# MoE round ordering for the sorted experts, and table-driven release of the expert weight ring for the overflow loop

A Trainium2 kernel in raw Bass, reviewed for correctness before it was run.

## The reference

~~~python
import math
import jax, jax.numpy as jnp
from jax import lax
import numpy as np
D_MODEL = 1024
BATCH = 1
SEQ = 1024
DEPTH = 1
DEC_BATCH = 8
DEC_SEQ = 8
PAST_LEN = 512
PAGE_SIZE = 128
D_MIX = D_MODEL
D_SSM = D_MIX // 2
D_ATTN = D_MIX - D_SSM
SSM_GROUP = 16
N_SSM_GROUPS = D_SSM // SSM_GROUP
SSM_STATE = 64
DT_MIN = 1e-3
DT_MAX = 1e-1
HEAD_DIM = 64
N_HEADS = D_ATTN // HEAD_DIM
D_IN = D_SSM + 3 * D_ATTN + N_HEADS
Q_BLOCK = 128
N_EXPERTS = 64
TOP_K = 6
N_EXPERT_GROUPS = 8
TOPK_GROUPS = 4
D_EXPERT = 256
D_SHARED = 256
ROUTED_SCALE = 2.5
MOE_BLOCK = 128
EPS = 1e-6
kernel_name = 'hymba_s5_fox_moe_adaln_step'
def _rmsnorm(x, g):
    xf = x.astype(jnp.float32)
    xf = xf * lax.rsqrt(jnp.mean(xf * xf, axis=-1, keepdims=True) + EPS)
    return xf * g.astype(jnp.float32)
def _norm_modulate(x, g, shift, scale):
    h = _rmsnorm(x, g) * (1.0 + scale[:, None, :]) + shift[:, None, :]
    return h.astype(x.dtype)
def _adaln(c, w, b, n):
    mod = jax.nn.silu(c.astype(jnp.float32)) @ w.astype(jnp.float32) + b.astype(jnp.float32)
    return jnp.split(mod, n, axis=-1)
def _swiglu(x, wg, wu, wd):
    return (jax.nn.silu(x @ wg) * (x @ wu)) @ wd
def _cmul(ar, ai, br, bi):
    return ar * br - ai * bi, ar * bi + ai * br
def _scan_combine(e1, e2):
    a1r, a1i, b1r, b1i = e1
    a2r, a2i, b2r, b2i = e2
    ar, ai = _cmul(a2r, a2i, a1r, a1i)
    br, bi = _cmul(a2r, a2i, b1r, b1i)
    return ar, ai, br + b2r, bi + b2i
def _s5_scan(u, h0, lam_re, lam_im, log_step, b_re, b_im, c_re, c_im, d_skip):
    f32 = jnp.float32
    lam_re = lam_re.astype(f32)
    lam_im = lam_im.astype(f32)
    dt = jnp.exp(log_step.astype(f32))[:, None]
    mag = jnp.exp(lam_re * dt)
    a_re = mag * jnp.cos(lam_im * dt)
    a_im = mag * jnp.sin(lam_im * dt)
    den = lam_re * lam_re + lam_im * lam_im
    n_re = a_re - 1.0
    f_re = (n_re * lam_re + a_im * lam_im) / den
    f_im = (a_im * lam_re - n_re * lam_im) / den
    b_re = b_re.astype(f32)
    b_im = b_im.astype(f32)
    bb_re = f_re[..., None] * b_re - f_im[..., None] * b_im
    bb_im = f_re[..., None] * b_im + f_im[..., None] * b_re
    bu_re = jnp.einsum('blgi,gpi->blgp', u, bb_re)
    bu_im = jnp.einsum('blgi,gpi->blgp', u, bb_im)
    if h0 is not None:
        init_re, init_im = _cmul(a_re, a_im, h0[0].astype(f32), h0[1].astype(f32))
        bu_re = bu_re.at[:, 0].add(init_re)
        bu_im = bu_im.at[:, 0].add(init_im)
    A_re = jnp.broadcast_to(a_re, bu_re.shape)
    A_im = jnp.broadcast_to(a_im, bu_im.shape)
    _, _, h_re, h_im = lax.associative_scan(_scan_combine, (A_re, A_im, bu_re, bu_im), axis=1)
    y = (jnp.einsum('blgp,gip->blgi', h_re, c_re.astype(f32))
         - jnp.einsum('blgp,gip->blgi', h_im, c_im.astype(f32))
         + d_skip.astype(f32) * u)
    return y, h_re[:, -1], h_im[:, -1]
def _fox_block(q, cq, q_pos, k, v, ck, k_pos):
    s = jnp.einsum('bqhd,bkhd->bhqk', q, k).astype(jnp.float32) * (HEAD_DIM ** -0.5)
    s = s + jnp.transpose(cq, (0, 2, 1))[..., :, None] - jnp.transpose(ck, (0, 2, 1))[..., None, :]
    causal = k_pos[None, :] <= q_pos[:, None]
    s = jnp.where(causal, s, -jnp.inf)
    p = jax.nn.softmax(s, axis=-1)
    return jnp.einsum('bhqk,bkhd->bqhd', p.astype(v.dtype), v)
def _hybrid_mixer(h, past, w_in, b_fgate, lam_re, lam_im, log_step, b_re, b_im, c_re, c_im,
                  d_skip, w_glu, b_glu, g_ssm_out, g_attn_out, w_out):
    Bn, L, _ = h.shape
    f32 = jnp.float32
    proj = h @ w_in
    u = proj[..., :D_SSM]
    q = proj[..., D_SSM:D_SSM + D_ATTN].reshape(Bn, L, N_HEADS, HEAD_DIM)
    k = proj[..., D_SSM + D_ATTN:D_SSM + 2 * D_ATTN].reshape(Bn, L, N_HEADS, HEAD_DIM)
    v = proj[..., D_SSM + 2 * D_ATTN:D_SSM + 3 * D_ATTN].reshape(Bn, L, N_HEADS, HEAD_DIM)
    fg = proj[..., D_SSM + 3 * D_ATTN:]
    logf = jax.nn.log_sigmoid(fg.astype(f32) + b_fgate.astype(f32))
    ug = u.astype(f32).reshape(Bn, L, N_SSM_GROUPS, SSM_GROUP)
    h0 = None if past is None else (past[0], past[1])
    y_ssm, hr, hi = _s5_scan(ug, h0, lam_re, lam_im, log_step, b_re, b_im, c_re, c_im, d_skip)
    y_ssm = jax.nn.gelu(y_ssm.reshape(Bn, L, D_SSM))
    y_ssm = y_ssm * jax.nn.sigmoid(y_ssm @ w_glu.astype(f32) + b_glu.astype(f32))
    if past is None:
        c_all = jnp.cumsum(logf, axis=1)
        nb = L // Q_BLOCK
        k_pos = jnp.arange(L, dtype=jnp.int32)
        qb = q.reshape(Bn, nb, Q_BLOCK, N_HEADS, HEAD_DIM).swapaxes(0, 1)
        cqb = c_all.reshape(Bn, nb, Q_BLOCK, N_HEADS).swapaxes(0, 1)
        pb = k_pos.reshape(nb, Q_BLOCK)
        o = lax.map(lambda a: _fox_block(a[0], a[1], a[2], k, v, c_all, k_pos), (qb, cqb, pb))
        o = o.swapaxes(0, 1).reshape(Bn, L, D_ATTN)
    else:
        k_past, v_past, logf_past = past[2], past[3], past[4]
        n_past = k_past.shape[1]
        k_all = jnp.concatenate([k_past.astype(k.dtype), k], axis=1)
        v_all = jnp.concatenate([v_past.astype(v.dtype), v], axis=1)
        c_all = jnp.cumsum(jnp.concatenate([logf_past.astype(f32), logf], axis=1), axis=1)
        k_pos = jnp.arange(n_past + L, dtype=jnp.int32)
        o = _fox_block(q, c_all[:, n_past:], k_pos[n_past:], k_all, v_all, c_all, k_pos)
        o = o.reshape(Bn, L, D_ATTN)
    merged = jnp.concatenate([_rmsnorm(y_ssm, g_ssm_out), _rmsnorm(o, g_attn_out)], axis=-1)
    out = merged.astype(h.dtype) @ w_out
    return out, (k, v, logf, hr, hi)
def _grouped_experts(x2, idx, wts, w_eg, w_eu, w_ed):
    T, Dm = x2.shape
    K = idx.shape[1]
    E = w_eg.shape[0]
    M = MOE_BLOCK
    A = T * K
    e_flat = idx.reshape(-1).astype(jnp.int32)
    tok_flat = jnp.arange(A, dtype=jnp.int32) // K
    order = jnp.argsort(e_flat, stable=True)
    e_sorted = e_flat[order]
    counts = jnp.bincount(e_flat, length=E).astype(jnp.int32)
    padded = ((counts + M - 1) // M) * M
    pad_end = jnp.cumsum(padded)
    pad_start = pad_end - padded
    start = jnp.cumsum(counts) - counts
    rank = jnp.arange(A, dtype=jnp.int32) - start[e_sorted]
    dest_sorted = pad_start[e_sorted] + rank
    n_rows = (-(-A // M)) * M + E * M
    n_blocks = n_rows // M
    src_tok = jnp.full((n_rows,), T, jnp.int32).at[dest_sorted].set(tok_flat[order])
    x_pad = jnp.concatenate([x2, jnp.zeros((1, Dm), x2.dtype)], axis=0)
    block_start = jnp.arange(n_blocks, dtype=jnp.int32) * M
    block_e = jnp.minimum(jnp.searchsorted(pad_end, block_start, side='right'), E - 1)
    xb = x_pad[src_tok].reshape(n_blocks, M, Dm)
    def run(a):
        xblk, e = a
        return _swiglu(xblk, w_eg[e], w_eu[e], w_ed[e])
    yb = lax.map(run, (xb, block_e)).reshape(n_rows, Dm)
    dest_flat = jnp.zeros((A,), jnp.int32).at[order].set(dest_sorted)
    y = (yb[dest_flat].reshape(T, K, Dm).astype(jnp.float32) * wts[..., None]).sum(axis=1)
    return y.astype(x2.dtype)
def _moe_ffn(h, w_router, router_bias, w_eg, w_eu, w_ed, w_sg, w_su, w_sd):
    Bn, L, Dm = h.shape
    x2 = h.reshape(-1, Dm)
    T = x2.shape[0]
    scores = jax.nn.sigmoid((x2 @ w_router).astype(jnp.float32))
    biased = scores + router_bias.astype(jnp.float32)
    per_group = N_EXPERTS // N_EXPERT_GROUPS
    grp_score = lax.top_k(biased.reshape(T, N_EXPERT_GROUPS, per_group), 2)[0].sum(-1)
    _, top_grp = lax.top_k(grp_score, TOPK_GROUPS)
    grp_mask = jax.nn.one_hot(top_grp, N_EXPERT_GROUPS, dtype=jnp.float32).sum(1) > 0
    expert_mask = jnp.repeat(grp_mask, per_group, axis=1)
    _, idx = lax.top_k(jnp.where(expert_mask, biased, -jnp.inf), TOP_K)
    w = jnp.take_along_axis(scores, idx, axis=1)
    w = w / jnp.sum(w, axis=-1, keepdims=True) * ROUTED_SCALE
    routed = _grouped_experts(x2, idx, w, w_eg, w_eu, w_ed)
    shared = _swiglu(x2, w_sg, w_su, w_sd)
    return (routed + shared).reshape(Bn, L, Dm)
def _block(x, c, past, w_ada, b_ada, g_norm1, w_in, b_fgate, lam_re, lam_im, log_step,
           b_re, b_im, c_re, c_im, d_skip, w_glu, b_glu, g_ssm_out, g_attn_out, w_out,
           g_norm2, w_router, router_bias, w_eg, w_eu, w_ed, w_sg, w_su, w_sd):
    sh1, sc1, gt1, sh2, sc2, gt2 = _adaln(c, w_ada, b_ada, 6)
    h = _norm_modulate(x, g_norm1, sh1, sc1)
    mix, state = _hybrid_mixer(h, past, w_in, b_fgate, lam_re, lam_im, log_step, b_re, b_im,
                               c_re, c_im, d_skip, w_glu, b_glu, g_ssm_out, g_attn_out, w_out)
    x = x + (gt1[:, None, :] * mix.astype(jnp.float32)).astype(x.dtype)
    h = _norm_modulate(x, g_norm2, sh2, sc2)
    ff = _moe_ffn(h, w_router, router_bias, w_eg, w_eu, w_ed, w_sg, w_su, w_sd)
    x = x + (gt2[:, None, :] * ff.astype(jnp.float32)).astype(x.dtype)
    return x, state
def setup_inputs(seed: int = 0) -> dict:
    key = jax.random.key(seed)
    keys = iter(jax.random.split(key, 48))
    f32 = jnp.float32
    D = D_MODEL
    def normal(shape, scale=1.0):
        return scale * jax.random.normal(next(keys), shape, f32)
    def gain(shape):
        return 1.0 + normal(shape, 0.05)
    n_pages = PAST_LEN // PAGE_SIZE
    n_used = DEC_BATCH * n_pages
    n_phys = n_used + n_used // 4
    page_table = jax.random.permutation(next(keys), n_phys)[:n_used].reshape(DEC_BATCH, n_pages).astype(jnp.int32)
    x_prompt = normal((BATCH, SEQ, D))
    x_sample = normal((DEC_BATCH, DEC_SEQ, D))
    c_prompt = normal((BATCH, D))
    c_sample = normal((DEC_BATCH, D))
    cache_k = normal((DEPTH, n_phys, PAGE_SIZE, N_HEADS, HEAD_DIM))
    cache_v = normal((DEPTH, n_phys, PAGE_SIZE, N_HEADS, HEAD_DIM))
    cache_logf = jax.nn.log_sigmoid(4.5 + normal((DEPTH, n_phys, PAGE_SIZE, N_HEADS)))
    state_ssm_re = normal((DEPTH, DEC_BATCH, N_SSM_GROUPS, SSM_STATE), 0.3)
    state_ssm_im = normal((DEPTH, DEC_BATCH, N_SSM_GROUPS, SSM_STATE), 0.3)
    w_ada = normal((DEPTH, D, 6 * D), 0.5 * D ** -0.5)
    b_ada = normal((DEPTH, 6 * D), 0.02)
    g_norm1 = gain((DEPTH, D))
    w_in = jnp.concatenate([normal((DEPTH, D, D_SSM + 3 * D_ATTN), D ** -0.5),
                            normal((DEPTH, D, N_HEADS), 0.3 * D ** -0.5)], axis=-1)
    b_fgate = jax.random.uniform(next(keys), (DEPTH, N_HEADS), f32, 3.0, 6.0)
    ssm_lambda_re = -0.5 + normal((DEPTH, N_SSM_GROUPS, SSM_STATE), 0.01)
    ssm_lambda_im = math.pi * jnp.arange(SSM_STATE, dtype=f32)[None, None, :] + normal((DEPTH, N_SSM_GROUPS, SSM_STATE), 0.01)
    ssm_log_step = jax.random.uniform(next(keys), (DEPTH, N_SSM_GROUPS), f32, math.log(DT_MIN), math.log(DT_MAX))
    ssm_b_re = normal((DEPTH, N_SSM_GROUPS, SSM_STATE, SSM_GROUP), (2 * SSM_GROUP) ** -0.5)
    ssm_b_im = normal((DEPTH, N_SSM_GROUPS, SSM_STATE, SSM_GROUP), (2 * SSM_GROUP) ** -0.5)
    ssm_c_re = normal((DEPTH, N_SSM_GROUPS, SSM_GROUP, SSM_STATE), (2 * SSM_STATE) ** -0.5)
    ssm_c_im = normal((DEPTH, N_SSM_GROUPS, SSM_GROUP, SSM_STATE), (2 * SSM_STATE) ** -0.5)
    ssm_d = normal((DEPTH, N_SSM_GROUPS, SSM_GROUP))
    w_glu = normal((DEPTH, D_SSM, D_SSM), D_SSM ** -0.5)
    b_glu = normal((DEPTH, D_SSM), 0.02)
    g_ssm_out = gain((DEPTH, D_SSM))
    g_attn_out = gain((DEPTH, D_ATTN))
    w_out = normal((DEPTH, D_MIX, D), D_MIX ** -0.5)
    g_norm2 = gain((DEPTH, D))
    w_router = normal((DEPTH, D, N_EXPERTS), D ** -0.5)
    router_bias = normal((DEPTH, N_EXPERTS), 0.01)
    w_exp_gate = normal((DEPTH, N_EXPERTS, D, D_EXPERT), D ** -0.5)
    w_exp_up = normal((DEPTH, N_EXPERTS, D, D_EXPERT), D ** -0.5)
    w_exp_down = normal((DEPTH, N_EXPERTS, D_EXPERT, D), D_EXPERT ** -0.5)
    w_sh_gate = normal((DEPTH, D, D_SHARED), D ** -0.5)
    w_sh_up = normal((DEPTH, D, D_SHARED), D ** -0.5)
    w_sh_down = normal((DEPTH, D_SHARED, D), D_SHARED ** -0.5)
    g_final = gain((D,))
    w_ada_final = normal((D, 2 * D), 0.5 * D ** -0.5)
    b_ada_final = normal((2 * D,), 0.02)
    return {'x_prompt': x_prompt, 'x_sample': x_sample, 'c_prompt': c_prompt, 'c_sample': c_sample,
            'cache_k': cache_k, 'cache_v': cache_v, 'cache_logf': cache_logf,
            'state_ssm_re': state_ssm_re, 'state_ssm_im': state_ssm_im, 'page_table': page_table,
            'w_ada': w_ada, 'b_ada': b_ada, 'g_norm1': g_norm1, 'w_in': w_in, 'b_fgate': b_fgate,
            'ssm_lambda_re': ssm_lambda_re, 'ssm_lambda_im': ssm_lambda_im, 'ssm_log_step': ssm_log_step,
            'ssm_b_re': ssm_b_re, 'ssm_b_im': ssm_b_im, 'ssm_c_re': ssm_c_re, 'ssm_c_im': ssm_c_im,
            'ssm_d': ssm_d, 'w_glu': w_glu, 'b_glu': b_glu, 'g_ssm_out': g_ssm_out,
            'g_attn_out': g_attn_out, 'w_out': w_out, 'g_norm2': g_norm2, 'w_router': w_router,
            'router_bias': router_bias, 'w_exp_gate': w_exp_gate, 'w_exp_up': w_exp_up,
            'w_exp_down': w_exp_down, 'w_sh_gate': w_sh_gate, 'w_sh_up': w_sh_up,
            'w_sh_down': w_sh_down, 'g_final': g_final, 'w_ada_final': w_ada_final,
            'b_ada_final': b_ada_final}
def reference(x_prompt, x_sample, c_prompt, c_sample, cache_k, cache_v, cache_logf,
              state_ssm_re, state_ssm_im, page_table, w_ada, b_ada, g_norm1, w_in, b_fgate,
              ssm_lambda_re, ssm_lambda_im, ssm_log_step, ssm_b_re, ssm_b_im, ssm_c_re, ssm_c_im,
              ssm_d, w_glu, b_glu, g_ssm_out, g_attn_out, w_out, g_norm2, w_router, router_bias,
              w_exp_gate, w_exp_up, w_exp_down, w_sh_gate, w_sh_up, w_sh_down, g_final,
              w_ada_final, b_ada_final):
    n_seq, n_pages = page_table.shape
    n_past = n_pages * PAGE_SIZE
    xp, xs = x_prompt, x_sample
    kp, vp, lfp, srp, sip = [], [], [], [], []
    ks, vs, lfs, srs, sis = [], [], [], [], []
    for l in range(DEPTH):
        lp = dict(w_ada=w_ada[l], b_ada=b_ada[l], g_norm1=g_norm1[l], w_in=w_in[l],
                  b_fgate=b_fgate[l], lam_re=ssm_lambda_re[l], lam_im=ssm_lambda_im[l],
                  log_step=ssm_log_step[l], b_re=ssm_b_re[l], b_im=ssm_b_im[l],
                  c_re=ssm_c_re[l], c_im=ssm_c_im[l], d_skip=ssm_d[l], w_glu=w_glu[l],
                  b_glu=b_glu[l], g_ssm_out=g_ssm_out[l], g_attn_out=g_attn_out[l],
                  w_out=w_out[l], g_norm2=g_norm2[l], w_router=w_router[l],
                  router_bias=router_bias[l], w_eg=w_exp_gate[l], w_eu=w_exp_up[l],
                  w_ed=w_exp_down[l], w_sg=w_sh_gate[l], w_su=w_sh_up[l], w_sd=w_sh_down[l])
        k_past = cache_k[l][page_table].reshape(n_seq, n_past, N_HEADS, HEAD_DIM)
        v_past = cache_v[l][page_table].reshape(n_seq, n_past, N_HEADS, HEAD_DIM)
        logf_past = cache_logf[l][page_table].reshape(n_seq, n_past, N_HEADS)
        past = (state_ssm_re[l], state_ssm_im[l], k_past, v_past, logf_past)
        xp, st_p = _block(xp, c_prompt, None, **lp)
        xs, st_s = _block(xs, c_sample, past, **lp)
        kp.append(st_p[0]); vp.append(st_p[1]); lfp.append(st_p[2]); srp.append(st_p[3]); sip.append(st_p[4])
        ks.append(st_s[0]); vs.append(st_s[1]); lfs.append(st_s[2]); srs.append(st_s[3]); sis.append(st_s[4])
    shp, scp = _adaln(c_prompt, w_ada_final, b_ada_final, 2)
    shs, scs = _adaln(c_sample, w_ada_final, b_ada_final, 2)
    y_prompt = _norm_modulate(xp, g_final, shp, scp)
    y_sample = _norm_modulate(xs, g_final, shs, scs)
    return (y_prompt, y_sample, jnp.stack(kp), jnp.stack(vp), jnp.stack(lfp), jnp.stack(srp), jnp.stack(sip),
            jnp.stack(ks), jnp.stack(vs), jnp.stack(lfs), jnp.stack(srs), jnp.stack(sis))
_drawn_inputs = setup_inputs
def setup_inputs(seed=0):
    import zlib
    import numpy as np
    out = dict(_drawn_inputs(seed))
    spreads = {}
    factors = {'ssm_lambda_re': 3.723, 'b_glu': 6.293}
    for name, (base, spread) in spreads.items():
        noise = np.random.default_rng([zlib.crc32(name.encode()), seed]).standard_normal(out[name].shape)
        drawn = base * np.exp(spread * noise) if base else spread * noise
        out[name] = __import__('jax').numpy.asarray(drawn.astype(out[name].dtype))
    for name, factor in factors.items():
        out[name] = (out[name] * factor).astype(out[name].dtype)
    return out
~~~

## The kernel before

This version passed the check below.

Parts that the change does not touch are left out, as marked.

~~~python
from contextlib import ExitStack
import numpy as np
import concourse.bass as bass
from concourse import mybir
ALU = mybir.AluOpType
ACT = mybir.ActivationFunctionType
F32 = mybir.dt.float32
BF16 = mybir.dt.bfloat16
I32 = mybir.dt.int32
AX = mybir.AxisListType
P = 128
D = 1024
KD = D // P
SEQ = 1024
CH = 8
NC_ = SEQ // CH
NSEQ = 8
NS = NSEQ * CH
T = SEQ + NS
NT = 9
H = 8
DH = 64
DA = H * DH
KA = DA // P
G = 32
GP = G // 2
GI = 16
NST = 64
PAGES = 4
PAGE = 128
PAST = PAGES * PAGE
E = 64
TOPK = 6
TOPG = 4
FE = 256
SCALE_ROUTED = 2.5
EPS = 1e-6
NM = 9
NADG = 4
KPER = 2
NPIECE = 4
NEG = -1e30
MAGIC = 12582912.0
MAXPAIR = (T * TOPK // P + E + 1) // 2
RING = 4
MAXBLK = 128
LANE = 32
CAPS = (10, 9, 9, 8, 8, 7) + (6,) * 5 + (5,) * 11 + (4,) * 8 + (3,) * 16 + (2,) * 14 + (1,) * 4
TWO_PI = 2.0 * np.pi
C1 = 6.28125
C2 = TWO_PI - C1
PI_SAFE = 3.1415925
IN_COLS = DA + 3 * DA + H
def rows(t):
    return P if t < 8 else NS
def sorted_rounds():
    left = {m: [r for r in range(E) if CAPS[r] % 4 == m] for m in range(4)}
    items = [[r] for r in left[0]]
    while left[1] and left[3]:
        items.append([left[3].pop(0), left[1].pop()] if CAPS[left[3][0]] > 4 else [left[1].pop(0), left[3].pop()])
    for m in (1, 2):
        while len(left[m]) > 1:
            items.append([left[m].pop(0), left[m].pop()])
    assert not (left[1] + left[2] + left[3]) and sum(CAPS) % 4 == 0
    length = lambda it: -(-sum(CAPS[r] for r in it) // 4)
    order, rounds, ahead = [], [], 0
    while items:
        it = min(items, key=lambda it: (abs(ahead + length(it) - len(it) - 1), len(it) if len(order) % 2 else -len(it), CAPS[it[0]]))
        items.remove(it)
        ahead += length(it) - len(it)
        a, cap_a = len(order), CAPS[it[0]]
        order += it
        rounds += [[(0, 4, a, 4 * i)] for i in range(cap_a // 4)]
        if len(it) == 2:
            n, m = cap_a % 4, CAPS[it[1]] % 4
            low, high = (n, a, cap_a - n), (m, a + 1, 0)
            if n < m:
                low, high = high, low
            rounds.append([(0, low[0], *low[1:]), (low[0], n + m, *high[1:])])
            rounds += [[(0, 4, a + 1, m + 4 * i)] for i in range(CAPS[it[1]] // 4)]
    return order, rounds
ORDER, ROUNDS = sorted_rounds()
NR = len(ROUNDS)
LAST_ROUND = [max(b for b, gs in enumerate(ROUNDS) if any(g[2] == k for g in gs)) for k in range(E)]
assert NR % 2 == 0 and LAST_ROUND[E - RING] <= NR - 2
def col_tiles(b):
    gs = ROUNDS[b]
    if len(gs) == 1 or gs[0][1] == 2 and gs[1][1] == 4:
        return [g[:3] for g in gs]
    return [(lane, lane + 1, g[2]) for g in gs for lane in range(g[0], g[1])]
class Slots:
    def __init__(self, filled, drained):
        self.filled, self.drained = filled, drained
        self.count = [0] * len(filled)
        self.use = {}
    def fill(self, pe, key, s):
        if self.count[s]:
            pe.wait_ge(self.drained[s], self.count[s])
        self.count[s] += 1
        self.use[key] = (s, self.count[s])
    def full(self, ins, key):
        ins.then_inc(self.filled[self.use[key][0]], 1)
    def wait_full(self, eng, key):
        s, n = self.use[key]
        eng.wait_ge(self.filled[s], n)
    def empty(self, ins, key):
        ins.then_inc(self.drained[self.use[key][0]], 1)
    def wait_empty(self, eng, key):
        s, n = self.use[key]
        eng.wait_ge(self.drained[s], n)
def hymba_program(nc, ap, out):
    ctx = ExitStack()
    with ctx:
        def sem(name):
            return ctx.enter_context(nc.semaphore(name))
        arena_t = ctx.enter_context(nc.sbuf_tensor("arena", [P, 48928], F32))
        tail_t = ctx.enter_context(nc.sbuf_tensor("tail", [P, 4280], F32))
        psum = ctx.enter_context(nc.psum_tensor("psum", [P, 8, 512], F32))
        h2_dram = nc.dram_tensor("h2_rows", (T, D), F32, kind="Internal").ap()
        y_dram = nc.dram_tensor("moe_rows", (2 * (T + P), D), F32, kind="Internal").ap()
        def arena(at, *shape, dt=F32, parts=P):
            n = int(np.prod(shape))
            v = arena_t[0:parts, at:at + (n if dt != BF16 else (n + 1) // 2)]
            if dt != F32:
                v = v.bitcast(dt)
            names = "abcd"[:len(shape)]
            if len(shape) > 1:
                v = v.rearrange(f"p ({' '.join(names)}) -> p {' '.join(names)}", **dict(zip(names[1:], shape[1:])))
            return v
        tail_at = [0]
        def small(*shape, dt=F32, parts=P):
            n = int(np.prod(shape))
            n4 = n if dt != BF16 else (n + 1) // 2
            at = tail_at[0]
            tail_at[0] += n4
            assert tail_at[0] <= 4280, tail_at
            v = tail_t[0:parts, at:at + n4]
            if dt != F32:
                v = v.bitcast(dt)
            names = "abcd"[:len(shape)]
            if len(shape) > 1:
                v = v.rearrange(f"p ({' '.join(names)}) -> p {' '.join(names)}", **dict(zip(names[1:], shape[1:])))
            return v
        slot = [psum[:, 0:2, :].rearrange("p a b -> p (a b)"), psum[:, 2:4, :].rearrange("p a b -> p (a b)")] + [psum[:, b, :] for b in range(4, 8)]
        slots = Slots([sem(f"slot_filled{i}") for i in range(6)], [sem(f"slot_drained{i}") for i in range(6)])
        ident = small(P)
        iota_row = small(P)
        iota_part = small(1)
        ones_col = small(1)
# ... lines 150 to 162 left out
        U = arena(8704, G, NC_ + NSEQ)
        Hp = arena(13056, 2, GP, NC_ + 1)
        w_u = arena(17184, KD, 512)
        S = arena(17184, 2, GP, NC_ + NSEQ)
        u = arena(21536, G, CH, GI)
        Ksb = arena(21536, G, P, parts=GI)
        pw = arena(21536, 2, GP, 9)
        pwr = arena(21824, 2, GP, 8)
# ... lines 171 to 174 left out
        BP = arena(25632, 2, GP, 8, GI)
        u8 = arena(25632, G, CH, GI, parts=NSEQ)
        CP = arena(29728, 2, GP, 9, GI)
        BS = arena(34336, GP, 2, 2, NST)
        M = arena(38432, G, P)
# ... lines 180 to 224 left out
        head_mask = arena(47712, DA, parts=NS)
        o_masked = arena(48224, DA, parts=NS)
        lf_pages = x_buf.rearrange("p a b -> p (a b)")[:, 0:256].rearrange("p (j n) -> p j n", j=PAGES)
        lf_s = x_buf.rearrange("p a b -> p (a b)")[0:NS, 256:776]
# ... lines 229 to 243 left out
        a8 = small(2, GP)
        b_fg = small(1, parts=H)
        rstd_y = small(NT)
        pages_t = small(NSEQ * PAGES, parts=1).bitcast(I32)
        y = arena(21536, CH, G, GI)
        y8 = arena(25632, CH, G, GI, parts=NSEQ)
        sq_junk = arena(13056, D)
        fin_out = arena(47648, 2, 2 * P)
        sig = arena(45600, 2, 512)
        lf_b = x_buf.rearrange("p a b -> p (a b)")[0:H, 0:T]
        lf_c = arena(39200, T, parts=H)
        lf_tok = arena(40288, NT * H)
        c_tok = arena(40432, CH * H)
# ... lines 257 to 262 left out
        sh_d = arena(17152, 2, D)
        ring = arena(4096, RING, 3, KD * FE)
        x_rows = arena(0, 2, D)
        xTs = arena(2048, 2, KD, P)
# ... lines 267 to 276 left out
        sort8 = arena(37216, NT, 8, 8)
        sel_b = arena(37792, NT, E, dt=BF16)
        g_score = arena(38080, NT, 8)
        g_left = arena(38152, NT, 8)
        top8 = arena(38224, NT, 8)
        cnt = arena(38296, E)
        nblk = arena(38360, E)
        ends = arena(38424, E)
        below = arena(38488, E)
        r_bias = arena(38552, E)
        blk_expert = arena(38616, 1)
        blk_base = arena(38617, 1)
        blk_tmp = arena(38618, 1)
        pad_row = arena(38619, 1)
        denom = arena(38620, NT)
        n_pairs_t = arena(38629, 1, parts=1).bitcast(I32)
        slot_cols = arena(38716, 2, 5)
        slot_v = arena(38636, 3)
        g_idx = arena(38644, 2).bitcast(I32)
        s_idx = arena(38646, 2).bitcast(I32)
        blk_rank = arena(38832, 2, 2, NT)
        tok_cols = arena(38736, 2, NT, 10, dt=BF16)
        onehot = arena(28672, 2, NT, P, dt=BF16)
        xb = x_buf.rearrange("p a b -> p (a b)")
        tok_all = xb[:, 0:1440].bitcast(BF16).rearrange("p (t e c) -> p t e c", t=NT, e=E)
        base_t = xb[:, 1440:1568]
        expert_i = xb[0:1, 1568:1696].bitcast(I32)
        sorted_i = arena(35488, E, parts=1).bitcast(I32)
        cap_row = arena(35552, E)
        key_row = arena(35616, E)
        key_col = arena(35680, 1)
        rank_col = arena(35681, 1)
        cap_col = arena(35682, 1)
        rank_is = arena(35684, E, dt=BF16)
        expert_id = arena(35716, P, dt=BF16)
        row_off = arena(35780, 4)
        row_all = arena(36064, NR + MAXBLK)
        w_all = arena(36264, NR + MAXBLK)
        hTs = xb[:, 1696:1952].rearrange("p (k c) -> p k c", k=2)
        y_zero_src = arena(30720, D)
        y_zero = y_zero_src
        fin_rows = arena(21536, 6, D)
        y_rows = arena(4352, NT, D)
        y_rows2 = [arena(13568 + D * t, D) if t < 5 else arena(27680 + D * (t - 5), D) for t in range(NT)]
        sq_junk2 = y_buf[:, 0, :]
        CHUNKS = [(0, 512), (512, 1024), (1024, T)]
        ATT = [(i, h) for h in range(H) for i in range(8)]
        N_PACK = 45
        N_PHYS = ap["cache_k"].shape[1]
        GLU_TILES = (range(0, 8), range(8, 9), range(0))
        CB_AT = 3
        def pt_keys(it):
            return range(0, ATT[it][0] + 1, 4)
        def groups_of(q):
            return range(8 * (q // 2) + q % 2, 8 * (q // 2 + 1), 2)
        def y_tile(t):
            return y[:, t].rearrange("p g i -> p (g i)")
        def square_y(act, i):
            n, m = divmod(i, KA)
            c0, c1 = CHUNKS[n]
            act.wait_ge(ys_ready, i + 1)
            if n and m == 0:
                slots.wait_full(act, ("SS", n - 1))
            act.activation(sq[:, m, 0:c1 - c0], ysT[:, m, c0:c1], ACT.Square).then_inc(sq_ready, 1)
        ld = {n: sem(f"ld_{n}") for n in ("pack", "step", "cond", "bc", "wu", "wglu", "wq", "wout", "router", "fgate")}
        ld_ada = [sem("ld_ada0"), sem("ld_ada1")]
        ld_x = [sem("ld_x0"), sem("ld_x1")]
        ld_res = sem("ld_res")
        ld_page = [sem("ld_page0"), sem("ld_page1")]
        ld_vpage = [sem("ld_vpage0"), sem("ld_vpage1")]
        y_scaled = sem("y_scaled")
        ld_lfp = sem("ld_lfp")
        ld_pt = sem("ld_pt")
# ... lines 350 to 394 left out
        (ones_set, fg_exp, ss_root, smp_pool, gate_ready, rows_stored, o_done, o_sq, x1_ready, x1_sq, xn2_ready, rstd2_ready, h2_ready, scores_ready,
         sh_gu_out, sh_h, ys2_ready, routed, blocks_ready, table_ready, shared_stored, ld_rb, ld_shared, idx_mm, turned, gu_done,
         ht_turned, down_done, onehot_ready, idx_read, xt_copied, h_done, ht_copied, y_act, y_dve, scatter_done, idx_done, g_done,
         rank_step, slot_step, row_step, pool_tick, scattered, routed_done, rows_ready, x2_ready, x2_sq, y_out_ready, pad_scores, cols_ready) = (sem(n) for n in (
            "ones_set fg_exp ss_root smp_pool gate_ready rows_stored o_done o_sq x1_ready x1_sq xn2_ready rstd2_ready h2_ready scores_ready "
# ... lines 400 to 433 left out
        def _(pe):
# ... lines 435 to 837 left out
            def weights_of(b, par, pair, s_, n):
                if isinstance(b, int) and b < NR:
                    for k in sorted({g[2] for g in ROUNDS[b]}):
                        pe.wait_ge(s_[k % RING], n * (k // RING + 1))
                    return [(lo * LANE, hi * LANE, RING - 1 - k % RING) for lo, hi, k in col_tiles(b)]
                pe.wait_ge(s_[par], pair * n + n * (E // RING + 1))
                return [(0, P, RING - 1 - par)]
            def gate_up(b, par, pair=0):
# ... lines 846 to 853 left out
            def down(b, par, pair=0):
# ... lines 855 to 858 left out
                for n in range(2):
                    for k in range(2):
                        for lo, hi, at in tiles:
                            ins = pe.matmul(slot[1][lo:hi, n * 512:(n + 1) * 512], hTs[:, k, lo:hi], ring[:, at, 2, k * D + n * 512:k * D + (n + 1) * 512], start=(k == 0), stop=(k == 1))
                ins.then_inc(down_done, 1)
            def turn_h(b, par):
                pe.wait_ge(h_done, b + 3)
# ... lines 866 to 883 left out
            with pe.Fori(0, n_pairs) as j:
                for par in range(2):
                    round_(j * 2 + (NR + par), par, j + (NR // 2 + 2), j, j + par)
            pe.wait_ge(y_act, n_pairs * 2 + (NR + 1))
            pe.wait_ge(y_dve, n_pairs * 2 + (NR + 1))
            pe.wait_ge(xt_copied, n_pairs * 2 + (NR + 3))
            pe.sem_inc(down_done, 2)
            pe.wait_ge(cols_ready, 1)
# ... lines 892 to 899 left out
        def _(dve):
            full, empty = slots.wait_full, slots.empty
            tt, ts, stt, cp = dve.tensor_tensor, dve.tensor_scalar, dve.scalar_tensor_tensor, dve.tensor_copy
            def cmul(dr, di, ar, ai, br, bi, t, sign=1):
                dlink(tt(t, ai, bi, ALU.mult))
                dlink(tt(dr, ar, br, ALU.mult))
# ... lines 906 to 1036 left out
            dve.sem_inc(k_ready, 1)
            def modulate(key, t, src, dst_of, scale, shift):
                full(dve, key)
                if t < 8:
# ... lines 1041 to 1228 left out
            dve.sem_inc(gate_ready, 1)
            slots.wait_empty(dve, ("O", len(ATT) - 1))
            slots.wait_empty(dve, ("O", len(ATT) - 2))
            dve.sem_inc(o_done, 1)
            dve.wait_ge(o_sq, NT)
# ... lines 1234 to 1260 left out
            for t in range(NT):
                modulate(("X2", t), t, slot[0], lambda k, t_=t: h2T[:, k, t_ * P:t_ * P + rows(t_)], a2, lambda k: mod_t[:, 24 + k])
            dlink(dve.memset(y_zero_src, 0.0))
            dve.sem_inc(routed, 1)
# ... lines 1265 to 1301 left out
            dlink(dve.reciprocal(denom, denom))
            dlink(tt(scores, scores, denom.unsqueeze(2).to_broadcast([P, NT, E]), ALU.mult))
            dlink(ts(scores, scores, SCALE_ROUTED, None, ALU.mult))
            dlink(cp(tok_all[:, :, :, 0], iota_part.unsqueeze(1).to_broadcast([P, NT, E])))
            dlink(ts(tok_all[:, :, :, 0], tok_all[:, :, :, 0], 1.0, None, ALU.add))
            dlink(cp(tok_all[:, :, :, 1], iota_row[:, 0:NT].unsqueeze(2).to_broadcast([P, NT, E])))
            dlink(cp(tok_all[:, :, :, 2], scores))
            dlink(tt(scores, scores, tok_all[:, :, :, 2], ALU.subtract))
            dlink(cp(tok_all[:, :, :, 3], scores))
            dlink(tt(scores, scores, tok_all[:, :, :, 3], ALU.subtract))
            dlink(cp(tok_all[:, :, :, 4], scores))
            full(dve, "RK")
            rk = slot[0][:, 0:NT * E].rearrange("p (t e) -> p t e", t=NT)
            empty(tt(rank, rk, sel_f, ALU.mult), "RK")
            slots.wait_empty(dve, "RK")
            dlink(ts(sel_f, sel_f, -1.0, None, ALU.add))
            dlink(tt(rank, rank, sel_f, ALU.add))
            full(dve, "CN")
            empty(cp(cnt, slot[5][:, 0:E]), "CN")
            slots.wait_empty(dve, "CN")
            dlink(stt(key_row, cnt, 64.0, iota_row[:, 0:E], ALU.mult, ALU.subtract))
            dlink(tt(below[0:E, :], key_row[0:E, :], ident[0:E, 0:E], ALU.mult))
            dlink(dve.tensor_reduce(key_col[0:E, :], below[0:E, :], AX.X, ALU.add))
            dlink(ts(below[0:E, :], key_row[0:E, :], key_col[0:E, 0:1], None, ALU.is_gt))
            dlink(dve.tensor_reduce(rank_col[0:E, :], below[0:E, :], AX.X, ALU.add))
            cp(expert_id[0:E, :], iota_part[0:E, :].to_broadcast([E, P]))
            ts(rank_is[0:E, :], iota_row[0:E, 0:E], rank_col[0:E, 0:1], None, ALU.is_equal)
            dlink(dve.memset(cap_col[0:E, :], 1.0))
            for c in range(2, CAPS[0] + 1):
                dlink(stt(cap_col[0:E, :], rank_col[0:E, :], float(sum(cap >= c for cap in CAPS)), cap_col[0:E, :], ALU.is_lt, ALU.add))
            dve.sem_inc(blocks_ready, 1)
            full(dve, "PM")
            dlink(cp(sorted_i, slot[5][0:1, 0:E]))
            empty(cp(cap_row, slot[5][:, E:2 * E]), "PM")
            slots.wait_empty(dve, "PM")
            dve.sem_inc(table_ready, 1)
            dlink(stt(cnt, cap_row, -float(LANE), cnt, ALU.mult, ALU.add))
            dlink(ts(nblk, cnt, 0.0, None, ALU.is_gt))
            for i in range(1, NT):
                dlink(stt(nblk, cnt, float(P * i), nblk, ALU.is_gt, ALU.add))
            dlink(dve.tensor_tensor_scan(ends, ones_col.to_broadcast([P, E]), nblk, 0.0, ALU.mult, ALU.add))
            dlink(ts(below, ends, iota_part[:, 0:1], None, ALU.is_le))
            dlink(dve.tensor_reduce(blk_expert, below, AX.X, ALU.add))
            dlink(tt(below, below, nblk, ALU.mult))
            dlink(dve.tensor_reduce(blk_base, below, AX.X, ALU.add))
            dlink(tt(blk_base, iota_part, blk_base, ALU.subtract))
            dlink(ts(blk_base, blk_base, float(P), None, ALU.mult))
            dlink(ts(blk_expert, blk_expert, float(E - 1), None, ALU.min))
            dlink(ts(below, iota_row[:, 0:E], blk_expert[:, 0:1], None, ALU.is_equal))
            dlink(tt(below, below, cap_row, ALU.mult))
            dlink(dve.tensor_reduce(blk_tmp, below, AX.X, ALU.add))
            dlink(stt(blk_base, blk_tmp, float(LANE), blk_base, ALU.mult, ALU.add))
            dlink(ts(blk_tmp, iota_part, ends[:, E - 1:E], 65536.0, ALU.is_ge, ALU.mult))
            dlink(tt(blk_base, blk_base, blk_tmp, ALU.add))
            dlink(ts(blk_tmp, ends[:, E - 1:E], 0.5, 0.25, ALU.mult, ALU.add))
            dlink(ts(blk_tmp, blk_tmp, MAGIC, -MAGIC, ALU.add, ALU.add))
            dlink(ts(blk_tmp, blk_tmp, 1.0, None, ALU.max))
            dlink(cp(n_pairs_t, blk_tmp[0:1, :]))
            dve.sem_inc(blocks_ready, 1)
            full(dve, "BT")
            dlink(cp(base_t, slot[1][:, 0:P]))
            empty(cp(expert_i, slot[1][0:1, P:2 * P]), "BT")
            slots.wait_empty(dve, "BT")
            for lane in range(4):
                dlink(ts(row_off[:, lane:lane + 1], iota_part, float(LANE * lane) if lane else 1e9, float(T + P), ALU.is_ge, ALU.mult))
            dlink(ts(pad_row, iota_part, float(T), None, ALU.add))
            dve.sem_inc(table_ready, 3)
            for s_, n in ((idx_read, 1), (h_done, 2), (ht_copied, 1), (y_dve, 1)):
                dve.sem_inc(s_, n)
            n_pairs = dve.value_load(n_pairs_t[0:1, 0:1], min_val=1, max_val=MAXPAIR)
            loop_step = [0]
            def rlink(ins, s_, val):
                ins.then_inc(s_, 1)
                dve.wait_ge(s_, val)
            groups_before = [sum(len(gs) for gs in ROUNDS[:b]) for b in range(NR + 1)]
            def rank_rows(b, par, blk=None):
                if blk is None:
                    dve.wait_ge(idx_mm, b + 1)
                    for g, (lo, hi, k, unit) in enumerate(ROUNDS[b]):
                        e = dve.value_load(sorted_i[0:1, ORDER[k]:ORDER[k] + 1], min_val=0, max_val=E - 1)
                        ts(blk_rank[:, par, g], rank[:, :, bass.ds(e, 1)].rearrange("p t e -> p (t e)"), float(LANE * (lo - unit)), None, ALU.add).then_inc(rank_step, 1)
                        cp(tok_cols[:, par, :, 5 * g:5 * g + 5], tok_all[:, :, bass.ds(e, 1), :].rearrange("p t a c -> p t (a c)"))
                    dve.wait_ge(rank_step, groups_before[b + 1])
                    for g, (lo, hi, k, unit) in enumerate(ROUNDS[b]):
                        w = (hi - lo) * LANE
                        ins = tt(onehot[:, par, :, lo * LANE:hi * LANE], iota_row[:, lo * LANE:hi * LANE].unsqueeze(1).to_broadcast([P, NT, w]), blk_rank[:, par, g].unsqueeze(2).to_broadcast([P, NT, w]), ALU.is_equal)
                    ins.then_inc(onehot_ready, 1)
                    return
                e = dve.value_load(expert_i[0:1, bass.ds(blk, 1)], min_val=0, max_val=E - 1)
                dve.wait_ge(idx_mm, b + 1)
                rlink(ts(blk_rank[:, par, 0], rank[:, :, bass.ds(e, 1)].rearrange("p t e -> p (t e)"), base_t[:, bass.ds(blk, 1)], None, ALU.subtract), rank_step, blk + (groups_before[NR] + 1))
                cp(tok_cols[:, par, :, 0:5], tok_all[:, :, bass.ds(e, 1), :].rearrange("p t a c -> p t (a c)"))
                tt(onehot[:, par], iota_row.unsqueeze(1).to_broadcast([P, NT, P]), blk_rank[:, par, 0].unsqueeze(2).to_broadcast([P, NT, P]), ALU.is_equal).then_inc(onehot_ready, 1)
            def slot_index(b, par):
                dve.wait_ge(idx_mm, b + 3)
                gs = ROUNDS[b] if isinstance(b, int) and b < NR else [(0, 4, 0, 0)]
                for g, (lo, hi, k, unit) in enumerate(gs):
                    ins = cp(slot_cols[lo * LANE:hi * LANE, par], slot[5][lo * LANE:hi * LANE, 5 * g:5 * g + 5])
                rlink(ins, idx_read, b + 2)
                dve.wait_ge(turned, b + 1)
                i0 = b * 5
                rlink(ts(slot_v[:, 0:1], slot_cols[:, par, 0:1], 1.0, None, ALU.min), slot_step, i0 + 1)
                rlink(stt(slot_v[:, 1:2], slot_cols[:, par, 1:2], float(P), slot_cols[:, par, 0:1], ALU.mult, ALU.add), slot_step, i0 + 2)
                rlink(tt(slot_v[:, 1:2], slot_v[:, 1:2], slot_v[:, 0:1], ALU.subtract), slot_step, i0 + 3)
                cp(g_idx[:, par:par + 1], slot_v[:, 1:2])
                rlink(ts(slot_v[:, 0:1], slot_v[:, 0:1], -1.0, 1.0, ALU.mult, ALU.add), slot_step, i0 + 4)
                at = slice(b, b + 1) if isinstance(b, int) else bass.ds(b, 1)
                stt(row_all[:, at], slot_v[:, 0:1], pad_row[:, 0:1], slot_v[:, 1:2], ALU.mult, ALU.add)
                rlink(tt(slot_v[:, 2:3], slot_cols[:, par, 2:3], slot_cols[:, par, 3:4], ALU.add), slot_step, i0 + 5)
                tt(w_all[:, at], slot_v[:, 2:3], slot_cols[:, par, 4:5], ALU.add).then_inc(idx_done, 1)
            def hidden(b, par):
                dve.wait_ge(g_done, b + 1)
                dve.wait_ge(ht_turned, b + 1)
                by_f = lambda a: a.rearrange("r (p k) -> r p k", k=2)
                tt(h_row[:, par, :].rearrange("r (k p) -> r p k", k=2), by_f(e_g[:, par, :]), by_f(slot[2 + par][:, FE:2 * FE]), ALU.mult).then_inc(h_done, 1)
            def hidden_out(b):
                dve.wait_ge(ht_turned, b + 3)
                dve.wait_ge(down_done, b + 2)
                cp(hTs.rearrange("p k c -> p (k c)"), slot[4][:, 0:2 * P]).then_inc(ht_copied, 1)
            rank_rows(0, 0)
# ... lines 1422 to 1431 left out
            dve.wait_ge(shared_stored, 1)
            def round_(b, par, ahead=None):
                at = slice(b, b + 1) if isinstance(b, int) else bass.ds(b, 1)
                mixed = ROUNDS[b][0][1] % 4 if isinstance(b, int) and b < NR else 0
# ... lines 1436 to 1438 left out
                rlink(ts(s_idx[:, par:par + 1], row_all[:, at], row_off[:, mixed:mixed + 1], None, ALU.add), row_step, b + 1)
                dve.wait_ge(down_done, b + 3)
                ts(y_buf[:, par, 512:D], slot[1][:, 512:D], w_all[:, at], None, ALU.mult).then_inc(y_dve, 1)
                hidden_out(b + 1)
# ... lines 1443 to 1446 left out
            with dve.Fori(0, n_pairs) as j:
                for par in range(2):
                    round_(j * 2 + (NR + par), par, j * 2 + (par + 5))
            dve.wait_ge(down_done, n_pairs * 2 + (NR + 2))
            for q, src in enumerate((mod_t[:, 40:48, 1:NM], af[:, :, 1:NM], mod_t[:, 48:56, 1:NM])):
                dlink(cp(fin_s_cols[:, q].rearrange("p k (b s) -> p k b s", b=NSEQ), src.unsqueeze(3).to_broadcast([P, KD, NSEQ, CH])))
# ... lines 1453 to 1472 left out
        def _(act):
# ... lines 1474 to 1483 left out
            def mod_out(g):
                full(act, ("ADT", g))
                for j in range(4):
                    for i in range(4):
                        c = 16 * g + 4 * j + i
                        last = i == 3 and j == 3
                        ins = f(mod_t[:, c, :], slot[4 + g % 2][:, i * P + 32 * j:i * P + 32 * j + NM], ACT.Identity, bias=pack_t[:, c:c + 1])
                        ins.then_inc(slots.drained[4 + g % 2] if last else act_step, 1)
                        if not last:
                            steps["act"] += 1
# ... lines 1494 to 1713 left out
            def round_(b, par):
                at = slice(b, b + 1) if isinstance(b, int) else bass.ds(b, 1)
                gate(b + 1, 1 - par)
                rows_turned(b + 2, par)
                act.wait_ge(down_done, b + 3)
                act.wait_ge(scatter_done, b + 1)
                act.wait_ge(idx_done, b + 1)
# ... lines 1721 to 1746 left out
        def _(pool):
            plink(pool.memset(cs_t, 0.0))
            plink(pool.memset(ident, 0.0))
            pool.affine_select(out=ident, in_=ident, compare_op=ALU.not_equal, fill=1.0, base=0, pattern=[[-1, P]], channel_multiplier=1).then_inc(consts, 1)
            pool.iota(iota_row, pattern=[[1, P]], base=0, channel_multiplier=0, allow_small_or_imprecise_dtypes=True).then_inc(consts, 1)
            pool.iota(iota_part, pattern=[[0, 1]], base=0, channel_multiplier=1, allow_small_or_imprecise_dtypes=True).then_inc(consts, 1)
            plink(pool.memset(ones_col, 1.0))
# ... lines 1754 to 1779 left out
            plink(pool.affine_select(out=v3, in_=v3, compare_op=ALU.is_ge, fill=0.0, base=CH - 1, pattern=[[CH, H], [0, DH]], channel_multiplier=-1))
            slots.wait_full(pool, ("O", len(ATT) - 1))
            plink(pool.memset(q_bd[:, :, :, :], 0.0))
            pool.sem_inc(smp_pool, 1)
# ... lines 1784 to 1800 left out
            def gather(b, par):
                pool.wait_ge(idx_done, b + 1)
                pool.wait_ge(turned, b + 1)
                pool.sem_inc(pool_tick, 1)
                pool.indirect_dma_start(x_rows[:, par, :], None, h2_dram, bass.IndirectOffsetOnAxis(ap=g_idx[:, par:par + 1], axis=0)).then_inc(gathered[par], 16)
            gather(0, 0)
            gather(1, 1)
# ... lines 1808 to 1830 left out
        def _(sp):
# ... lines 1832 to 1848 left out
            for name, n in (("b_ada", 48), ("b_ada_final", 16), ("g_norm1", 8), ("g_norm2", 8), ("g_final", 8), ("b_glu", 4), ("g_ssm_out", 4), ("g_attn_out", 4)):
                dma(pack[at:at + n, :], vec(ap[name], name not in ("b_ada_final", "g_final"))).then_inc(ld["pack"], 16)
                at += n
            dma(pack2[0:16, :], ap["ssm_lambda_re"].rearrange("l (g a) n -> (l g) (a n)", a=2)).then_inc(ld["pack"], 16)
# ... lines 1853 to 1915 left out
            for b in range(NSEQ):
                for j in range(PAGES):
                    i = b * PAGES + j
                    pg = sp.value_load(pages_t[0:1, i:i + 1], min_val=0, max_val=N_PHYS - 1)
                    dma(lf_pages[:, j, b * H:(b + 1) * H], ap["cache_logf"][0, bass.ds(pg, 1)].rearrange("a p h -> (a p) h")).then_inc(ld_lfp, 16)
                dma(lf_s[b * H:(b + 1) * H, PAST:PAST + CH], lf[:, SEQ + b * CH:SEQ + (b + 1) * CH]).then_inc(lf_moved, 16)
            def load_pages(b, dst, src, done):
                for j in range(PAGES):
                    i = b * PAGES + j
                    pg = sp.value_load(pages_t[0:1, i:i + 1], min_val=0, max_val=N_PHYS - 1)
                    dma(dst[:, b % 2, j, :], ap[src][0, bass.ds(pg, 1)].rearrange("a p h d -> (a p) (h d)")).then_inc(done[b % 2], 16)
            for b in range(NSEQ):
                if b >= 2:
# ... lines 1929 to 1962 left out
            sp.wait_ge(routed, 1)
            dma(y_dram[T:, :].rearrange("(a p) d -> p a d", p=E), y_zero[0:E, :].unsqueeze(1).to_broadcast([E, (T + 2 * P) // E, D])).then_inc(stored_h2[1], 16)
            for t in range(NT - 1):
                sp.wait_ge(ys2_ready, t + 1)
                store(sp, y_dram[t * P:t * P + rows(t), :], y_buf[0:rows(t), t % 2, :], stored_ys[t % 2])
            eg = ap["w_exp_gate"][0].rearrange("e (p k) n -> e p (k n)", p=P)
            eu = ap["w_exp_up"][0].rearrange("e (p k) n -> e p (k n)", p=P)
            ed = ap["w_exp_down"][0].rearrange("e (p k) n -> e p (k n)", p=P)
            def load_expert(e, q):
                dst = ring[:, RING - 1 - q]
                for i, w_e in enumerate((eg, eu, ed)):
                    dma(dst[:, i, :], w_e[bass.ds(e, 1)].rearrange("a p n -> (a p) n")).then_inc(ld_gu[q] if i < 2 else ld_down[q], 16)
            def load_sorted(k):
                e = sp.value_load(sorted_i[0:1, ORDER[k]:ORDER[k] + 1], min_val=0, max_val=E - 1)
                if k >= RING:
                    sp.wait_ge(down_done, 2 + LAST_ROUND[k - RING] + 1)
                load_expert(e, k % RING)
            sp.wait_ge(table_ready, 1)
            slots.wait_full(sp, ("W", NT - 1, 1))
            load_sorted(0)
            t = NT - 1
            sp.wait_ge(ys2_ready, NT)
            store(sp, y_dram[t * P:t * P + rows(t), :], y_buf[0:rows(t), t % 2, :], stored_ys[t % 2])
            for k in range(1, RING):
                load_sorted(k)
            sp.wait_ge(stored_ys[0], 80)
            sp.wait_ge(stored_ys[1], 64)
            sp.wait_ge(stored_h2[1], 80)
            sp.sem_inc(shared_stored, 1)
            for k in range(RING, E):
                load_sorted(k)
            sp.wait_ge(table_ready, 4)
            n_pairs = sp.value_load(n_pairs_t[0:1, 0:1], min_val=1, max_val=MAXPAIR)
            with sp.Fori(0, n_pairs) as j:
                for q in range(2):
                    e = sp.value_load(expert_i[0:1, bass.ds(j * 2 + q, 1)], min_val=0, max_val=E - 1)
                    sp.wait_ge(down_done, j * 2 + (NR + q + 1))
                    load_expert(e, q)
            sp.sem_inc(ld_gu[0], 32)
            sp.wait_ge(routed_done, 1)
            for t in range(NT):
                dma(y_rows[0:rows(t), t, :], y_dram[t * P:t * P + rows(t), :]).then_inc(ld_y[t], 16)
                dma(y_rows2[t][0:rows(t), :], y_dram[T + P + t * P:T + P + t * P + rows(t), :]).then_inc(ld_y[t], 16)
            for t in range(NT):
                sp.wait_ge(y_out_ready, t + 1)
                dst = out["y_prompt"][0].rearrange("(c t) d -> t c d", t=CH)[t] if t < 8 else out["y_sample"].rearrange("b s d -> (b s) d")
                store(sp, dst, x1[0:rows(t), t, :])
            sp.wait_ge(stored, n_stored[0])
            sp.wait_ge(stored_k[0], 80)
            sp.wait_ge(stored_k[1], 64)
_INS = ['x_prompt', 'x_sample', 'c_prompt', 'c_sample', 'cache_k', 'cache_v', 'cache_logf', 'state_ssm_re', 'state_ssm_im', 'page_table',
        'w_ada', 'b_ada', 'g_norm1', 'w_in', 'b_fgate', 'ssm_lambda_re', 'ssm_lambda_im', 'ssm_log_step', 'ssm_b_re', 'ssm_b_im',
        'ssm_c_re', 'ssm_c_im', 'ssm_d', 'w_glu', 'b_glu', 'g_ssm_out', 'g_attn_out', 'w_out', 'g_norm2', 'w_router', 'router_bias',
        'w_exp_gate', 'w_exp_up', 'w_exp_down', 'w_sh_gate', 'w_sh_up', 'w_sh_down', 'g_final', 'w_ada_final', 'b_ada_final']
_OUTS = [('y_prompt', (1, SEQ, D)), ('y_sample', (NSEQ, CH, D)),
         ('k_prompt', (1, 1, SEQ, H, DH)), ('v_prompt', (1, 1, SEQ, H, DH)), ('logf_prompt', (1, 1, SEQ, H)),
         ('ssm_re_prompt', (1, 1, G, NST)), ('ssm_im_prompt', (1, 1, G, NST)),
         ('k_sample', (1, NSEQ, CH, H, DH)), ('v_sample', (1, NSEQ, CH, H, DH)), ('logf_sample', (1, NSEQ, CH, H)),
         ('ssm_re_sample', (1, NSEQ, G, NST)), ('ssm_im_sample', (1, NSEQ, G, NST))]
def kernel(**inputs):
    import numpy as _np
    import concourse.bacc as _bacc
    from concourse import mybir as _mybir
    from concourse.bass_utils import run_bass_kernel_spmd as _run
    nc = _bacc.Bacc("TRN2", target_bir_lowering=False, num_devices=1)
    arrays, ap, out = {}, {}, {}
    for name in _INS:
        a = _np.ascontiguousarray(inputs[name])
        arrays[f"in_{name}"] = a
        ap[name] = nc.dram_tensor(f"in_{name}", a.shape, _mybir.dt.from_np(a.dtype), kind="ExternalInput").ap()
    for name, shape in _OUTS:
        out[name] = nc.dram_tensor(f"out_{name}", shape, _mybir.dt.float32, kind="ExternalOutput").ap()
    hymba_program(nc, ap, out)
# ... lines 2036 to 2038 left out
~~~

## The change

The change reorders the static expert rounds: short, even and long items are spread evenly, and the single experts that need two rounds go last, so weight loads stay level with compute. Because those last experts leave two of the four ring slots idle, the overflow loop's first two weight loads can start earlier. A small integer table, `release_i`, gives the `down_done` value that each overflow load must wait for: the last sorted use of its slot for the first two, and the old formula for the rest.

~~~diff
--- before.py
+++ after.py
@@ -62,13 +62,16 @@
         while len(left[m]) > 1:
             items.append([left[m].pop(0), left[m].pop()])
     assert not (left[1] + left[2] + left[3]) and sum(CAPS) % 4 == 0
     length = lambda it: -(-sum(CAPS[r] for r in it) // 4)
-    order, rounds, ahead = [], [], 0
-    while items:
-        it = min(items, key=lambda it: (abs(ahead + length(it) - len(it) - 1), len(it) if len(order) % 2 else -len(it), CAPS[it[0]]))
-        items.remove(it)
-        ahead += length(it) - len(it)
+    last = [it for it in items if len(it) < length(it) and len(it) == 1]
+    rest = [it for it in items if it not in last]
+    spread = []
+    for sign, shift in ((1, 0.2), (-1, 0.7), (0, 0.5)):
+        same = [it for it in rest if (length(it) > len(it)) - (length(it) < len(it)) == sign]
+        spread += [((i + shift) / len(same), it) for i, it in enumerate(same)]
+    order, rounds = [], []
+    for it in [it for _, it in sorted(spread)] + last:
         a, cap_a = len(order), CAPS[it[0]]
         order += it
         rounds += [[(0, 4, a, 4 * i)] for i in range(cap_a // 4)]
         if len(it) == 2:
@@ -81,9 +84,9 @@
     return order, rounds
 ORDER, ROUNDS = sorted_rounds()
 NR = len(ROUNDS)
 LAST_ROUND = [max(b for b, gs in enumerate(ROUNDS) if any(g[2] == k for g in gs)) for k in range(E)]
-assert NR % 2 == 0 and LAST_ROUND[E - RING] <= NR - 2
+assert NR % 2 == 0 and LAST_ROUND[E - RING] <= NR - 2 and LAST_ROUND[E - RING + 1] <= NR - 1
 def col_tiles(b):
     gs = ROUNDS[b]
     if len(gs) == 1 or gs[0][1] == 2 and gs[1][1] == 4:
         return [g[:3] for g in gs]
@@ -309,8 +312,10 @@
         cap_col = arena(35682, 1)
         rank_is = arena(35684, E, dt=BF16)
         expert_id = arena(35716, P, dt=BF16)
         row_off = arena(35780, 4)
+        release_f = arena(35784, P, parts=1)
+        release_i = arena(35912, P, parts=1).bitcast(I32)
         row_all = arena(36064, NR + MAXBLK)
         w_all = arena(36264, NR + MAXBLK)
         hTs = xb[:, 1696:1952].rearrange("p (k c) -> p k c", k=2)
         y_zero_src = arena(30720, D)
@@ -1334,8 +1339,13 @@
             dlink(cp(sorted_i, slot[5][0:1, 0:E]))
             empty(cp(cap_row, slot[5][:, E:2 * E]), "PM")
             slots.wait_empty(dve, "PM")
             dve.sem_inc(table_ready, 1)
+            dlink(ts(release_f, iota_row[0:1, :], float(NR + 1), None, ALU.add))
+            for q in range(2):
+                ins = dve.memset(release_f[:, q:q + 1], float(LAST_ROUND[E - RING + q] + 3))
+            dlink(ins)
+            dlink(cp(release_i, release_f))
             dlink(stt(cnt, cap_row, -float(LANE), cnt, ALU.mult, ALU.add))
             dlink(ts(nblk, cnt, 0.0, None, ALU.is_gt))
             for i in range(1, NT):
                 dlink(stt(nblk, cnt, float(P * i), nblk, ALU.is_gt, ALU.add))
@@ -1995,9 +2005,10 @@
             n_pairs = sp.value_load(n_pairs_t[0:1, 0:1], min_val=1, max_val=MAXPAIR)
             with sp.Fori(0, n_pairs) as j:
                 for q in range(2):
                     e = sp.value_load(expert_i[0:1, bass.ds(j * 2 + q, 1)], min_val=0, max_val=E - 1)
-                    sp.wait_ge(down_done, j * 2 + (NR + q + 1))
+                    release = sp.value_load(release_i[0:1, bass.ds(j * 2 + q, 1)], min_val=3, max_val=NR + MAXBLK)
+                    sp.wait_ge(down_done, release)
                     load_expert(e, q)
             sp.sem_inc(ld_gu[0], 32)
             sp.wait_ge(routed_done, 1)
             for t in range(NT):
~~~

## The check

The check is the build for the chip, then a run in the instruction-level simulator with its race detector on. The run must end, and the outputs must be finite and agree with the reference within bounds. The ways it can end:

A. it passes
B. a data race: two accesses to the same memory (SBUF, PSUM or DRAM) that nothing orders, a PSUM bank conflict among them
C. a semaphore race: a wait that different increments can meet, or an increment or clear that is not ordered with a wait and can change what the wait sees
D. deadlock or hang: instructions wait on each other for ever, whether the build finds the cycle, the simulator stops, or the run times out
E. NaN or inf turns up in an output or on the way
F. wrong values: finite, but they differ from the reference by more than the check allows
G. a read of memory that was never written or still holds another tile's data, or an access out of bounds
H. the build refuses the kernel: no space, an operand or instruction that the hardware rules do not allow, or a check of the builder such as low-precision accumulation
I. the chip stops the program with an error

## The review, before the run

**Round table.** `CAPS` sums to 248, so `NR` = 62. The residues mod 4 number 10, 17, 20 and 17, so every expert whose residue is not 0 pairs off. `last` holds the two cap-8 singles, k = 62 (rounds 58, 59) and k = 63 (rounds 60, 61). The spread part ends with a [5, 3] pair, k = 60 and 61, in rounds 56 and 57. Hence `LAST_ROUND[60] = LAST_ROUND[61] = 57`, and both asserts hold.

**Deadlock in the static rounds.** A round holds at most two experts, so the first round of k is at least two after `LAST_ROUND[k - RING]`. A `gate_up` issued one round ahead still finds its load released. Safe.

**The release table.** Entry n is n + 63, and entries 0 and 1 become 60. Entry 127 is 190 = `NR + MAXBLK`, so the bounds fit. The loop reads at most index 115. For n ≥ 2 the value equals the old `j * 2 + (NR + q + 1)`. The first memset precedes a linked instruction, the second memset, on the same in-order engine, the pattern already used for `expert_id` and `rank_is`. SP reads only after `sp.wait_ge(table_ready, 4)`, which follows the linked `cp(release_i, release_f)`. Safe.

**Space.** `release_f` and `release_i` occupy 35784 to 36040, between `row_off` (ends 35784) and `row_all` (starts 36064). The neighbouring scratch from 35488 is already reused at this stage. Some aliases are not shown, so a small doubt stays.

**Ring slots.** Overflow block 0 overwrites the slot of k = 60 after `down_done` reaches 60, which is round 57's down. No later sorted round reads that slot. The overwrite itself is ordered.

**Load semaphores.** This place deserves the least trust. PE waits for overflow weights with `pe.wait_ge(s_[par], pair * n + n * (E // RING + 1))`. For gate and up of block 0 that is `ld_gu[0]` ≥ 32 · 17 = 544. The sixteen sorted loads of slot 0 give 512, and the block 0 load adds 32.

SP also adds 32 by hand right after the loop: `sp.sem_inc(ld_gu[0], 32)`. It satisfies the look-ahead `gate_up` past the last block, and it is safe if PE has already passed its wait for the last real slot-0 load.

In the old code the last trip's q = 1 wait supplied that. With one pair it waited for `NR + 2` = 64, the down of round 61. The look-ahead arguments (`j + par`) and the ACT order, `gate(b + 1, 1 - par)` before the wait for round b's down, indicate that `gate_up(62)` comes before that down. PE had therefore consumed block 0's load before the manual increment.

Now both waits of trip 0 are 60. `n_pairs` is at least 1 and is exactly 1 when overflow fits in two blocks, which the generous `CAPS` (7936 slots for 6528 assignments) make likely. SP then sees 60, issues block 0 and block 1, leaves the loop and increments at once. PE has only finished round 57, and block 0's DMAs may still be in flight.

`ld_gu[0]` can reach 512 + 32 = 544 from the manual increment alone, or from the two DMAs. The DMA page of the Trainium skill warns of this arithmetic: another increment on a shared semaphore can fill the count before the data has landed. Four rounds of slack may hide it in time, but nothing orders it. The matmuls of `gate_up(62)` could then read a half-written ring slot.

With two or more pairs the last trip uses the unchanged formula, and this place is sound. `ld_down` and `ld_gu[1]` get no manual increment and are sound.

**Numerics.** Expert order affects only scheduling and the order in which the scatters add; the float-to-int release values are small exact integers.

A 0.17, B 0.17, C 0.56, D 0.02, E 0.01, F 0.02, G 0.02, H 0.02, I 0.01

Forecast: C

## The result

The version failed with a semaphore race.

~~~text
SemaphoreRace: PE (I-7287) waits for semaphore $230 ld_gu0 >= 544, which can be met by SP (I-20713) (incremented it to 528), SP (I-20714) (incremented it to 544) and also by SP (I-20756) (incremented it to 576): on hardware the wait may pass after either.
~~~

## The repair

A later version passed the same check. Against the failing version:

~~~diff
--- before.py
+++ after.py
@@ -2003,18 +2003,19 @@
                 load_sorted(k)
             sp.wait_ge(table_ready, 4)
             n_pairs = sp.value_load(n_pairs_t[0:1, 0:1], min_val=1, max_val=MAXPAIR)
             with sp.Fori(0, n_pairs) as j:
                 for q in range(2):
                     e = sp.value_load(expert_i[0:1, bass.ds(j * 2 + q, 1)], min_val=0, max_val=E - 1)
                     release = sp.value_load(release_i[0:1, bass.ds(j * 2 + q, 1)], min_val=3, max_val=NR + MAXBLK)
                     sp.wait_ge(down_done, release)
                     load_expert(e, q)
+            sp.wait_ge(down_done, n_pairs * 2 + (NR + 1))
             sp.sem_inc(ld_gu[0], 32)
             sp.wait_ge(routed_done, 1)
             for t in range(NT):
                 dma(y_rows[0:rows(t), t, :], y_dram[t * P:t * P + rows(t), :]).then_inc(ld_y[t], 16)
                 dma(y_rows2[t][0:rows(t), :], y_dram[T + P + t * P:T + P + t * P + rows(t), :]).then_inc(ld_y[t], 16)
             for t in range(NT):
                 sp.wait_ge(y_out_ready, t + 1)
                 dst = out["y_prompt"][0].rearrange("(c t) d -> t c d", t=CH)[t] if t < 8 else out["y_sample"].rearrange("b s d -> (b s) d")
                 store(sp, dst, x1[0:rows(t), t, :])
~~~

## Why

The sorted experts make sixteen loads into the slot that `ld_gu[0]` counts. Each load adds 16 for gate and 16 for up, so the count stands at 512. PE's wait for an overflow block is `pe.wait_ge(s_[par], pair * n + n * (E // RING + 1))`. With `pair` 0 and `n` 32 this is 32 · 17 = 544, the value in the message. Block 0's gate and up loads carry the count to 528 and 544, so they are the increments named as I-20713 and I-20714.

I-20756 raises the count to 576 in a step beyond 544. `sp.sem_inc(ld_gu[0], 32)` directly after a one-pair loop gives exactly 544 + 32. A second pair would have brought two steps of 16, to 560 and 576. So the run most likely had `n_pairs` = 1, and I-20756 is the increment by hand. It serves PE's look-ahead past the last block: the round call passes `j + par`, so with one pair the next slot-0 wait is 32 + 544 = 576.

After round b's down, `down_done` is b + 3. In the version that passed, the loop's last wait with one pair was `j * 2 + (NR + q + 1)` with j = 0 and q = 1. With `NR` = 62 that is 64, the down of round 61. It held back the loads of block 1 and also, because the increment follows in SP's program order, the increment itself. That version passed, so PE's wait for 544 lay before that down.

The change replaces the wait by `sp.wait_ge(down_done, release)`. The first two table entries are `LAST_ROUND[E - RING + q] + 3`. Experts 60 and 61 both end in round 57, so both entries are 60. That is right for overwriting the ring slots. It no longer says anything about PE's later wait on `ld_gu[0]`.

The order that fails is then as follows. PE finishes round 57's down. SP passes both waits of the only trip, issues the loads of blocks 0 and 1, leaves the loop and adds 32. Nothing requires block 0's DMAs to have landed, nor PE to have passed its wait. The count can reach 544 as 512 + 32 with neither DMA complete, so different increments can meet the wait.

The repair is one line, `sp.wait_ge(down_done, n_pairs * 2 + (NR + 1))`, before the increment. With one pair it waits for 65, the down of round 62. In general it waits for round `NR + 2 * n_pairs - 2`, the slot-0 block of the last pair. That down uses the hidden rows computed with that block's gate and up weights, so PE must already have passed its wait for the last real slot-0 load.

This is a cure: the increment is ordered after the wait it could falsely meet. The early release of the two loads stays as it was. The repair leaves the round order, the table and the loop's waits alone, so they needed no correction to pass.

The body of PE's round is left out, so the exact place of I-7287 in it is inferred from the values. That `n_pairs` was 1 is inferred from the step to 576.

## On a chip

Yes, it could do harm: the wait could pass on the increment by hand while block 0's gate or up weights are still in flight, and the matmuls would read stale or half-written ring data, giving wrong values without an error. This rests on the code and on the DMA page of the Trainium skill, which says that when two DMAs in flight share one semaphore, the later one's completions can let a wait pass before the earlier one's data has landed; an increment by hand fills the count in the same way. Whether about four rounds of slack would hide it in practice is not shown.

## The review in hindsight

The forecast was right, and it named the very increment. The deciding step asked what the loop's old wait did besides protecting the ring slot: "In the old code the last trip's q = 1 wait supplied that." Then it put in the new value 60 and followed SP out of a one-pair loop: "SP then sees 60, issues block 0 and block 1, leaves the loop and increments at once." The figure 544 is in the tool's message, and 512 and the extra 32 agree with its 528 and 576.

One detail is wrong, without consequence. The review says that "The spread part ends with a [5, 3] pair". The pairs of residue 2 are appended to `items` after the pairs of residues 1 and 3, so the last item of the balanced class is a [6, 2] pair. It also takes two rounds, with both experts in the second, so rounds 56 and 57 and the value 60 stand.

## What to carry to other kernels

When a wait is loosened so that a load can start earlier, list everything that follows the wait in that engine's program order, not only the load. A later increment by hand on a shared semaphore may have been ordered only by the old wait, and then needs something in its place, such as a wait of its own. Work the loop out for the smallest trip count, since the special first entries may be the last ones too. Where two sources add to one semaphore and a wait counts only the first, check that the second cannot run until the first has landed or the waiter has passed on it.
